# A change to a kernel

A Trainium2 kernel in raw Bass for eight cores. Each change is traced through the code before it is run; then its result is given, and at the end why.

## The inputs

From the reference program:

~~~python
D_MODEL = 1024
BATCH = 1
SEQ = 512
DEPTH = 1
MEM_LEN = 256
EPS = 1e-6
M_HEADS = 4
M_INNER = 2 * D_MODEL
M_HD = M_INNER // M_HEADS
M_CONV = 4
M_CHUNK = 128
A_HEADS = 8
A_QK = D_MODEL // 16
A_V = 2 * A_QK
A_WIDTH = A_HEADS * A_V
Q_BLOCK = 128
X_HEADS = 4
X_HD = D_MODEL // X_HEADS
X_WIDTH = X_HEADS * X_HD
REL_BUCKETS = 32
REL_MAX_DIST = 128
D_FF = 2816
N_BRANCH = 3
IN_SIZES = [M_INNER, M_INNER, M_HEADS, M_HEADS,
            A_HEADS * 2 * A_QK, A_HEADS * 2 * A_QK, A_WIDTH,
            X_WIDTH, N_BRANCH * D_MODEL]
IN_WIDTH = sum(IN_SIZES)
IN_SPLITS = [int(s) for s in np.cumsum(IN_SIZES)[:-1]]
kernel_name = 'hybrid_mlstm_diffattn_xattn_block'
~~~

The reference program's inputs, by name, type and shape, before any split over the cores:

~~~text
x: float32 [1, 512, 1024]
mem: float32 [1, 256, 1024]
positions: int32 [512]
rel_bias: float32 [32, 8]
ffn1_norm: float32 [1, 1024]
ffn1_w_gu: float32 [1, 1024, 5632]
ffn1_w_down: float32 [1, 2816, 1024]
mix_norm: float32 [1, 1024]
mem_norm: float32 [1, 1024]
w_in: float32 [1, 1024, 11272]
b_if: float32 [1, 8]
b_gate: float32 [1, 3072]
m_conv_w: float32 [1, 4, 2048]
m_conv_b: float32 [1, 2048]
m_wq: float32 [1, 4, 512, 512]
m_wk: float32 [1, 4, 512, 512]
m_wv: float32 [1, 4, 512, 512]
m_head_norm: float32 [1, 2048]
a_lam_q1: float32 [1, 64]
a_lam_k1: float32 [1, 64]
a_lam_q2: float32 [1, 64]
a_lam_k2: float32 [1, 64]
a_head_norm: float32 [1, 1024]
w_mem_kv: float32 [1, 1024, 2048]
w_branch_m: float32 [1, 2048, 1024]
w_branch_a: float32 [1, 1024, 1024]
w_branch_x: float32 [1, 1024, 1024]
w_out: float32 [1, 1024, 1024]
ffn2_norm: float32 [1, 1024]
ffn2_w_gu: float32 [1, 1024, 5632]
ffn2_w_down: float32 [1, 2816, 1024]
final_norm: float32 [1024]
~~~

## The kernel

This version passes the check below. Parts that the changes do not touch are left out, as marked.

~~~python
from contextlib import ExitStack
import numpy as np
import concourse.bass as bass
from concourse import mybir
F32 = mybir.dt.float32
F32R = mybir.dt.float32r
BF16 = mybir.dt.bfloat16
I32 = mybir.dt.int32
ALU = mybir.AluOpType
ACT = mybir.ActivationFunctionType
AX = mybir.AxisListType
CORES = 8
P = 128
S = 512
Q = S // CORES
OWN = slice(S - Q, S)
D = 1024
KD = D // P
NT = S // P
F = 2816
KF = F // P
COLS = 256
EPS = 1e-6
KB = 1024
MEM = 256
MT = MEM // P
M_HEADS = 4
M_INNER = 2 * D
M_HD = M_INNER // M_HEADS
MK = M_HD // P
XM = M_HEADS * MK
A_HEADS = 8
A_QK = 64
X_HEADS = 4
X_HD = D // X_HEADS
BUCKETS = 32
LAM_INIT = 0.2
M_SCALE = M_HD ** -0.5
A_SCALE = A_QK ** -0.5
X_SCALE = X_HD ** -0.5
HIDE = -1e30
KEYS4 = S // 4
QSTEP = 16
BSTEPS = Q // QSTEP
HALF = D // 2
C_XM, C_O, C_IF = 0, M_INNER, 2 * M_INNER
C_QA = C_IF + 2 * M_HEADS
C_KA, C_VA, C_QX, C_G = C_QA + D, C_QA + 2 * D, C_QA + 3 * D, C_QA + 4 * D
F_ROW = 32
GU = F // COLS
PARTS = ((0, 4), (4, 8), (8, GU))
LAST = len(PARTS) - 1
MEM_UNITS = (5, 6, 8, 9)
X_PARTS = ((0, 1), (1, 2), (2, 4), (4, 6), (6, 8))
AHEAD = 2
QA_HEAD = 2
GATE = {0: 0, 1: 1, 3: 2}
HI_SLOTS, HI_LATER = 3, 2
ROOT = {name: i + 1 for i, name in enumerate(("ffn1", "mem", "mix", "ffn2", "final"))}
def fill_blocks(h):
    if h + 1 < M_HEADS:
        return ("xm", 2 * (h + 1)), ("xm", 2 * (h + 1) + 1)
    return (("ka", 0), ("ka", 1)) if h + 1 == M_HEADS else (("ka", 2), ("ka", 3))
def next_fill(h):
    return fill_blocks(h + 1)[0] if h + 1 < M_HEADS else ("ka", 2)
def fill_shape(name):
    return name, f"w_{name[0]}", name[1], KD, COLS, True
def side_blocks(h):
    if h == QA_HEAD:
        return [(("qa", c), "w_qa", c, 2, D, False) for c in range(4)]
    return [(("g", GATE[h], c), "w_g", 4 * GATE[h] + c, 2, D, False) for c in range(4)]
def weight_blocks():
    order = []
    def split(name, tensor, index, kts=KD, cols=COLS):
        order.append((name, tensor, index, kts, cols, True))
    def plain(name, tensor, index, kts, cols):
        order.append((name, tensor, index, kts, cols, False))
# ... lines 78 to 92 left out
    for h in range(M_HEADS):
        if h:
            plain(("wv", h - 1), "wv", h - 1, MK, M_HD)
        f0, f1 = fill_blocks(h)
        order.append(fill_shape(f0))
        plain(("wq", h), "wq", h, MK, M_HD)
        for c in range(2):
            plain(("o", h, c), "w_o", 2 * h + c, 4, M_HD)
        plain(("wk", h), "wk", h, MK, M_HD)
        if h == 0:
            for c in range(4):
                plain(("xv", c), "w_xv", c, 4, 2 * X_HD)
        order.extend(side_blocks(h))
        order.append(fill_shape(f1))
    plain(("wv", M_HEADS - 1), "wv", M_HEADS - 1, MK, M_HD)
    for name in fill_blocks(M_HEADS):
        order.append(fill_shape(name))
    def values(half):
        for c in (2 * half, 2 * half + 1):
            plain(("va", c), "w_va", c, KD, COLS)
    def branch(name, lo, hi):
        for c in range(lo, hi):
            plain((name, c), f"w_{name}", c, 2, D)
# ... lines 116 to 130 left out
BLOCKS = weight_blocks()
NUMBER = {b[0]: n for n, b in enumerate(BLOCKS)}
SPLIT = [n for n, b in enumerate(BLOCKS) if b[5]]
SPLIT_NO = {n: i for i, n in enumerate(SPLIT)}
HALVED = [b[0] for b in BLOCKS if b[0][0] in ("down1", "xm", "ka")]
HALF_NO = {name: i for i, name in enumerate(HALVED)}
def hi_slots():
    held = [-1] * HI_SLOTS
    out = []
    for i, n in enumerate(SPLIT):
        later = i - SPLIT_NO[NUMBER[("if", 0)]] - 1
        slot = (later % HI_SLOTS) if later < 0 else later % HI_LATER
        out.append((slot, held[slot]))
        held[slot] = n
    return out
HI = hi_slots()
SLOTS = ([(144 + 8 * i, None) for i in range(4)] + [(136, ("up1", 3)), (192, ("if", 0))]
# ... lines 148 to 151 left out
def ring():
    held = [-1 if gate is None else NUMBER[gate] for _, gate in SLOTS]
    loads = [0] * len(SLOTS)
    out = []
    for n in range(len(BLOCKS)):
        slot = min((s for s in range(len(SLOTS)) if held[s] < n), key=lambda s: held[s])
        loads[slot] += 1 if n else 0
        out.append((slot, loads[slot], held[slot]))
        held[slot] = n
    return out
RING = ring()
TURNS = ["qx"] + [f"x{_h}" for _h in range(X_HEADS)]
# ... lines 164 to 166 left out
TURN = {n: i for i, n in enumerate(TURNS)}
ROWS = [n for n in TURNS if n[0] != "y" or n == "yx"]
ROW = {n: i for i, n in enumerate(ROWS)}
PAR = {}
# ... lines 171 to 175 left out
PAR_COLS = _col
C_IDENT, C_FOLD, C_MASK = 0, P, 2 * P
CONST_COLS = 2 * P + Q
def build(nc, t):
    with ExitStack() as ctx:
        build_in(nc, t, ctx)
def build_in(nc, t, ctx):
    def sem(name):
        return ctx.enter_context(nc.semaphore(name))
    base = -(-nc.sbuf_base // 64) * 64
    def at(name, kb, shape, dtype=F32):
        return nc.alloc_sbuf_tensor_at(name, shape, dtype, offset=base + int(kb * KB))
# ... lines 188 to 204 left out
    smalls = at("smalls", 116.5, [P, 64])
    eps_c = at("eps_c", 116.75, [P, 1])
    tokc = at("tokc", 116.8125, [P, NT, M_HEADS])
    lam4 = at("lam4", 118.625, [A_QK, 4])
# ... lines 209 to 253 left out
    xc = [at(f"xc{i}", (56.0625, 72.125)[i], [P, MK, S]) for i in range(2)]
    xm_tok = at("xm_tok", 80.125, [P, NT, M_HD])
    tok = [at(f"tok{i}", 96 + 2 * i, [P, HALF]) for i in range(2)]
    q_f = at("q_f", 100, [P, MK, Q])
# ... lines 258 to 286 left out
    ident_r = at("ident_r", 207, [P, P], F32R)
    fold = cst[:, C_FOLD:C_FOLD + P]
    stack = cst[:, C_FOLD:C_FOLD + Q]
    mask = cst[:, C_MASK:C_MASK + Q]
    bias_dram = nc.dram_tensor("bias_dram", [A_HEADS * 4, Q, KEYS4], F32, kind="Internal").ap()
    pair = [ctx.enter_context(nc.psum_tensor(f"pair{i}", [P, 2, S], F32)) for i in range(4)]
    def bank(b):
        return pair[b // 2][:, b % 2, :]
    def turned(b, tiles=MK):
        return bank(b)[:, 0:tiles * Q].rearrange("p (k q) -> p k q", q=Q)
    def pcol(name, k=0, n=1):
        return par[:, PAR[name][0] + k:PAR[name][0] + k + n]
    def half_rows(half):
        return slice(half * Q, (half + 1) * Q)
    def quarter(n):
        return slice(n * COLS, (n + 1) * COLS)
# ... lines 303 to 310 left out
    chain_d, chain_a = sem("chain_d"), sem("chain_a")
# ... lines 312 to 330 left out
    tok_made, y_tok_made, tok_turned, fm_made = sem("tok_made"), sem("y_tok_made"), sem("tok_turned"), sem("fm_made")
# ... lines 332 to 335 left out
    pv_ready, den_made = sem("pv_ready"), sem("den_made")
    y_sq_made, y_folded, rms_made = sem("y_sq_made"), sem("y_folded"), sem("rms_made")
    zeros_made, ka_made, xt2_summed, xt2_made = sem("zeros_made"), sem("ka_made"), sem("xt2_summed"), sem("xt2_made")
    a_scored, a_shifted, a_exp, a_mixed = sem("a_scored"), sem("a_shifted"), sem("a_exp"), sem("a_mixed")
# ... lines 340 to 352 left out
    def done(engine, name):
        engine.wait_ge(block_done, NUMBER[name] + 1)
    def tile_done(engine, name, j):
        if j == 0:
            engine.wait_ge(half_done, HALF_NO[name] + 1)
        else:
            done(engine, name)
# ... lines 360 to 383 left out
    def _(pool):
        pool.dma_start(pos_i[:, :], t["pos"]).then_inc(pos_loaded, 16)
        pool.dma_start(rb[:, :], t["rb"]).then_inc(pos_loaded, 16)
        pool.memset(ones[:, :], 1.0).then_inc(consts_made, 1)
        pool.memset(eps_c[:, :], EPS).then_inc(consts_made, 1)
        pool.memset(lamc[0:A_QK, :], 1.0).then_inc(consts_made, 1)
        pool.wait_ge(x_ready, KD)
# ... lines 391 to 421 left out
    def _(act):
        a = nc.scalar
        chain = [0]
        def link(ins):
            chain[0] += 1
            ins.then_inc(chain_a, 1)
            act.wait_ge(chain_a, chain[0])
        def hi(n):
            kts, cols = BLOCKS[n][3:5]
            slot, loads, _ = RING[n]
            i = SPLIT_NO[n]
            act.wait_ge(raw_loaded[slot], 16 * loads)
            hi_slot, before = HI[i]
            if before >= 0:
                act.wait_ge(block_done, before + 1)
            a.activation(w_hi[hi_slot][:, 0:kts * cols], w_raw[slot][:, 0:kts * cols], ACT.Copy)\
                .then_inc(hi_made, 1)
        def ahead(name):
            hi(SPLIT[SPLIT_NO[NUMBER[name]] + AHEAD])
        def hi_of(name):
            hi(NUMBER[name])
        def ln_table():
            link(a.activation(smalls[:, 49:50], eps_c[:, 0:1], ACT.Ln))
        def rsqrt_mean(count, out, ln, src, n):
            ln_table()
            act.wait_ge(norm_summed, count)
            link(a.activation(ln, src, ACT.Ln, bias=eps_c[:, 0:1], scale=1.0 / n))
            a.activation(out, ln, ACT.Exp, scale=-0.5).then_inc(root_made, 1)
        act.wait_ge(consts_made, 3)
        a.activation(smalls[:, 48:49], eps_c[:, 0:1], ACT.Square)
        act.wait_ge(gains_loaded, 16)
        def x_hi(k):
            for g, (k0, k1) in enumerate(X_PARTS):
                if k == k0:
                    act.wait_ge(x_loaded[g], 16)
            a.activation(h_hl[:, 0, k, :], xT[:, k, :], ACT.Copy, scale=pcol("ffn1_norm", k)).then_inc(x_hi_made, 1)
        for k in range(0, KD, 2):
            x_hi(k)
# ... lines 460 to 470 left out
        def bias_step(i):
            act.wait_ge(bias_summed, i + 1)
            if i:
                act.wait_ge(bias_stored, 64 * i)
            a.activation(bias_out[:, :], bank(7), ACT.Identity, bias=rb_base).then_inc(bias_made, 1)
        def mem_rows(n):
            act.wait_ge(mem_turned, n + 1)
            a.activation(mem_tok[:, n // 2, n % 2 * HALF:(n % 2 + 1) * HALF], bank(6), ACT.Copy).then_inc(mem_tok_made, 1)
        def gate_act(i):
            act.wait_ge(gate_scaled, i + 1)
            a.activation(gate_s[:, :, :], gate_s[:, :, :], ACT.Silu).then_inc(gate_made, 1)
        ahead(("gate1", 0))
        gate_act(0)
        for p, (lo, hi_) in enumerate(PARTS):
# ... lines 485 to 504 left out
            for m in range(KD):
                if m % 2 == 0:
                    ahead(("down1", p, m // 2))
                if p == LAST:
                    act.wait_ge(x_added, p * KD + m + 1)
                    a.activation(h_hl[:, 0, m, :], xT[:, m, :], ACT.Copy, scale=pcol("mix_norm", m)).then_inc(h_hi_made, 1)
                    if m >= 3:
                        act.wait_ge(mix_sq_added, m - 2)
# ... lines 513 to 518 left out
        def rows(name, src):
            i = ROW[name]
            if i >= 2:
                act.wait_ge(tok_turned, TURN[ROWS[i - 2]] + 1)
            a.activation(tok[i % 2][:, 0:src.shape[1]], src, ACT.Copy).then_inc(tok_made, 1)
        def tap3(x):
            h, e = divmod(x, MK)
            act.wait_ge(xm_made, x + 1)
            a.activation(xc[h % 2][:, e, :], xm_f[h % 2][:, e, 3:3 + S], ACT.Identity, bias=pcol("m_conv_b", x),
                         scale=pcol("m_conv_w", 16 * 3 + x)).then_inc(tap_made, 1)
        def silu(x):
            h, e = divmod(x, MK)
            act.wait_ge(conv_made, x + 1)
            a.activation(xc[h % 2][:, e, :], xc[h % 2][:, e, :], ACT.Silu).then_inc(silu_made, 1)
        def token_major(h, st):
            act.wait_ge(xt_turned, NT * h + st + 1)
            a.activation(xm_tok[:, st, :], bank(2), ACT.Copy).then_inc(xt_made, 1)
# ... lines 536 to 538 left out
        act.wait_ge(g_scaled, 1)
        a.activation(g_i[:, :], g_t[0:M_HEADS, :], ACT.Identity, bias=bif[:, 0:1])
        link(a.activation(g_f[:, :], g_t[F_ROW:F_ROW + M_HEADS, :], ACT.Copy))
        link(a.activation(g_f[:, :], g_f[:, :], ACT.Identity, bias=bif[:, 1:2]))
        link(a.activation(g_a[:, :], g_f[:, :], ACT.Abs))
        link(a.activation(g_a[:, :], g_a[:, :], ACT.Exp, scale=-1.0))
        a.activation(g_a[:, :], g_a[:, :], ACT.Ln, bias=ones[0:M_HEADS, 0:1]).then_inc(g_pre, 1)
        tap3(0)
        tap3(1)
        done(act, ("qx", 3))
        rows("qx", bank(3))
        tap3(2)
        act.wait_ge(g_rows_made, 1)
        a.activation(g_own[:, 1:3, :], g_own[:, 1:3, :], ACT.Exp).then_inc(g_em_made, 1)
        tap3(3)
        hi_of(("xm", 2))
        for h in range(2):
            done(act, ("xk", h))
            rows(f"x{h}", bank(3 - h % 2))
        silu(0)
        silu(1)
        for h in range(2, X_HEADS):
            done(act, ("xk", h))
            rows(f"x{h}", bank(3 - h % 2))
        act.wait_ge(w_arg, 1)
        a.activation(wT[:, :, :, :], wT[:, :, :, :], ACT.Exp).then_inc(w_made, 1)
        silu(2)
        silu(3)
        def x_exps():
            act.wait_ge(x_max, 1)
            for p in range(2):
                ins = a.activation(p_x[:, p, :], bank(3)[:, p * MEM:(p + 1) * MEM], ACT.Exp,
                                   bias=smalls[:, 18 + p:19 + p], scale=X_SCALE, accum_out=smalls[:, 20 + p:21 + p])
            ins.then_inc(x_exp, 1)
        def x_turns():
            act.wait_ge(x_turned, 1)
            a.activation(x_T[:, :, :, :].rearrange("p a b c -> p (a b c)"), bank(3), ACT.Copy).then_inc(x_T_made, 1)
        def pm_copy(n):
            act.wait_ge(pm_summed, n + 1)
            a.activation(pm[n // 2][:, n % 2 * 2:n % 2 * 2 + 2, :],
                         bank(2 + n % 2).rearrange("p (k c) -> p k c", k=2), ACT.Copy).then_inc(pm_made, 1)
        def head_sq(h):
            done(act, ("wv", h))
            act.wait_ge(den_made, h + 1)
            a.activation(junk[:, :], bank(3)[:, 0:COLS], ACT.Square, scale=smalls[:, 36:37],
                         accum_out=smalls[:, 40:41]).then_inc(y_sq_made, 1)
        def head_rms(h):
            act.wait_ge(y_folded, h + 1)
            link(a.activation(smalls[:, 41:42], bank(7)[:, 386:387], ACT.Ln, bias=eps_c[:, 0:1], scale=1.0 / M_HD))
            a.activation(smalls[:, 42:43], smalls[:, 41:42], ACT.Exp, scale=-0.5).then_inc(rms_made, 1)
        for h in range(M_HEADS):
            f0, f1 = fill_blocks(h)
            more = h + 1 < M_HEADS
            x0 = MK * (h + 1)
            def after_tile(f, j):
                if more:
                    tap3(x0 + 2 * f + j)
            if h:
                act.wait_ge(pv_ready, h)
                rows(f"p{h - 1}", bank(6)[:, COLS:])
            after_tile(0, 0)
            if h:
                head_sq(h - 1)
            if more:
                silu(x0)
            after_tile(0, 1)
            if h:
                head_rms(h - 1)
            else:
                x_exps()
            done(act, ("wq", h))
            rows(f"q{h}", bank(5)[:, 0:COLS])
            if more:
                silu(x0 + 1)
            done(act, ("o", h, 1))
            if h:
                act.wait_ge(y_tok_made, h)
            a.activation(o_f[:, :], bank(4)[:, 0:COLS], ACT.Sigmoid).then_inc(o_made, 1)
            if h == 0:
                x_turns()
                for n in range(4):
                    pm_copy(n)
            token_major(h, 0)
            done(act, ("wk", h))
            rows(f"k{h}", bank(5)[:, 0:COLS])
            token_major(h, 1)
            if h == 0:
                done(act, ("xv", 3))
                rows("yx", bank(3))
            hi_of(f1)
            token_major(h, 2)
            if h == QA_HEAD:
                done(act, ("qa", 3))
                rows("qa", bank(4))
            else:
                act.wait_ge(g_added, GATE[h] + 1)
                a.activation(g_sig[:, GATE[h], :], g_sig[:, GATE[h], :], ACT.Sigmoid).then_inc(g_sig_made, 1)
            hi_of(next_fill(h))
            after_tile(1, 0)
            token_major(h, 3)
            act.wait_ge(scored, h + 1)
            a.activation(s_row[:, :], bank(6)[:, 0:COLS], ACT.Copy).then_inc(s_row_made, 1)
            if more:
                silu(x0 + 2)
            after_tile(1, 1)
            if more:
                silu(x0 + 3)
        def exps(e):
            act.wait_ge(a_shifted, e + 1)
            a.activation(probs[e % 2][:, :], probs[e % 2][:, :], ACT.Exp, bias=smalls[:, 8 + e % 2:9 + e % 2],
                         scale=A_SCALE, accum_out=smalls[:, 10 + e % 2:11 + e % 2]).then_inc(a_exp, 1)
        def x_tok_copy(i):
            act.wait_ge(xt2_summed, i + 1)
            st, c = divmod(i, 2)
            a.activation(x_tok[:, st, c * HALF:(c + 1) * HALF], bank(2 - i % 2 * 2), ACT.Copy,
                         scale=r_tok[:, st:st + 1]).then_inc(xt2_made, 1)
        def xa_copy(n):
            act.wait_ge(xa_summed, n + 1)
            half, p = divmod(n, 4)
            a.activation(xa[half][:, 2 * p:2 * p + 2, :, :],
                         bank(1 - n % 2).rearrange("p (k h q) -> p k h q", k=2, q=Q), ACT.Copy).then_inc(xa_made, 1)
        def a_rms(half):
            done(act, ("va", 2 * half + 1))
            sq2, ln2 = smalls[:, 24 + 2 * half:26 + 2 * half], smalls[:, 56 + 2 * half:58 + 2 * half]
            for j in range(2):
                ins = a.activation(junk[:, j * P:(j + 1) * P], bank(4 + half)[:, j * P:(j + 1) * P], ACT.Square,
                                   accum_out=sq2[:, j:j + 1])
                if j:
                    link(ins)
            link(a.activation(ln2, sq2, ACT.Ln, bias=eps_c[:, 0:1], scale=1.0 / P))
            a.activation(smalls[:, 28 + 2 * half:30 + 2 * half], ln2, ACT.Exp, scale=-0.5).then_inc(a_r_made, 1)
        act.wait_ge(pv_ready, M_HEADS)
        rows(f"p{M_HEADS - 1}", bank(6)[:, COLS:])
        hi_of(("ka", 3))
        head_sq(M_HEADS - 1)
        head_rms(M_HEADS - 1)
        exps(0)
        exps(1)
# ... lines 677 to 693 left out
        def mg_copy(n):
            act.wait_ge(mg_turned, n + 1)
            a.activation(mg[:, 4 * n:4 * n + 4, :], turned(6 + n), ACT.Copy).then_inc(mg_made, 1)
        def rms(first, out):
            for n in range(2):
                act.wait_ge(x2_made, first + n + 1)
                a.activation(m_t[:, quarter(n)], xo[:, quarter(n)], ACT.Square,
                             accum_out=smalls[:, 43 + n:44 + n]).then_inc(x2_sq_made, 1)
            ln_table()
            act.wait_ge(x2_folded, first // 2 + 1)
            link(a.activation(smalls[:, 45:46], bank(7)[:, 386:387], ACT.Ln, bias=eps_c[:, 0:1], scale=1.0 / D))
            a.activation(out, smalls[:, 45:46], ACT.Exp, scale=-0.5).then_inc(root_made, 1)
        mg_copy(0)
        mg_copy(1)
        rms(0, smalls[:, 46:47])
        act.wait_ge(root_made, ROOT["ffn2"])
        def act2_copy(i):
            act.wait_ge(act2_turned, i + 1)
            a.activation(act2_T[:, 2 * i:2 * i + 2, :], turned(2 + i % 2, 2), ACT.Copy).then_inc(act2_ready, 1)
        for i in range(GU + 1):
            if i < GU:
                done(act, ("gu2", i, 1))
                if i >= 2:
                    act.wait_ge(act2_made, i - 1)
                a.activation(gs2[i % 2][:, :], bank(i % 2)[:, 0:P], ACT.Silu, scale=smalls[:, 46:47])\
                    .then_inc(g2_silu, 1)
            if i:
# ... lines 721 to 723 left out
    def _(dve):
        v = nc.vector
        chain = [0]
        def link(ins):
            chain[0] += 1
            ins.then_inc(chain_d, 1)
            dve.wait_ge(chain_d, chain[0])
        def lo(n):
            kts, cols = BLOCKS[n][3:5]
            slot, i = RING[n][0], SPLIT_NO[n]
            dve.wait_ge(hi_made, i + 1)
            w = slice(0, kts * cols)
            v.tensor_tensor(w_lo[slot][:, w], w_raw[slot][:, w], w_hi[HI[i][0]][:, w].bitcast(F32), ALU.subtract)\
                .then_inc(lo_made, 1)
        def ahead(name):
            lo(SPLIT[SPLIT_NO[NUMBER[name]] + AHEAD])
        def lo_of(name):
            lo(NUMBER[name])
        def cols_bc(cols, tiles):
            return cols.unsqueeze(2).to_broadcast([P, tiles, Q])
# ... lines 744 to 779 left out
        def bias_step(i):
            if i >= 2:
                dve.wait_ge(bias_summed, i - 1)
            v.tensor_tensor(past[i % 2][:, :, :],
                            pq_s[:, i * QSTEP:(i + 1) * QSTEP].unsqueeze(2).to_broadcast([P, QSTEP, KEYS4]),
                            pk_s[:, :].unsqueeze(1).to_broadcast([P, QSTEP, KEYS4]), ALU.is_ge).then_inc(past_made, 1)
        def x_lo(k0, k1):
            for k in range(k0, k1):
                dve.wait_ge(x_hi_made, k + 1)
                v.scalar_tensor_tensor(out=h_hl[:, 1, k, :], in0=xT[:, k, :], scalar=pcol("ffn1_norm", k),
                                       in1=h_hl[:, 0, k, :].bitcast(F32), op0=ALU.mult, op1=ALU.subtract)\
                    .then_inc(x_ready, 1)
        def first_part(k):
            w = slice(k * COLS, (k + 2) * COLS)
            last = k + 2 == KD
            dve.wait_ge(hi_made if last else first_hi, 1 if last else k // 2 + 1)
            v.tensor_tensor(w_lo[RING[0][0]][:, w], w_raw[RING[0][0]][:, w], w_hi[HI[0][0]][:, w].bitcast(F32),
                            ALU.subtract).then_inc(lo_made if last else first_lo, 1)
        def scale_gate(i):
            done(dve, ("gate1", i))
            if i:
                dve.wait_ge(act_made, i)
            v.tensor_tensor(gate_s[:, :, :], pair[0][:, :, :], r_both, ALU.mult).then_inc(gate_scaled, 1)
# ... lines 803 to 817 left out
        def add_square(m):
            dve.wait_ge(mix_sq_made, m + 1)
            if m > 1:
                dve.wait_ge(mix_sq_added, m - 1)
            v.tensor_tensor(sq_sum[:, :], sq_sum[:, :], sqb[m % 2][:, :], ALU.add).then_inc(mix_sq_added, 1)
# ... lines 823 to 880 left out
        def xm_copy(x):
            h, e = divmod(x, MK)
            tile_done(dve, ("xm", x // 2), x % 2)
            v.tensor_tensor(xm_f[h % 2][:, e, 3:3 + S], bank(x % 2), valid[:, :], ALU.mult).then_inc(xm_made, 1)
        def taps(x):
            h, e = divmod(x, MK)
            dve.wait_ge(tap_made, x + 1)
            for tap in range(3):
                ins = v.scalar_tensor_tensor(out=xc[h % 2][:, e, :], in0=xm_f[h % 2][:, e, tap:tap + S],
                                             scalar=pcol("m_conv_w", 16 * tap + x), in1=xc[h % 2][:, e, :],
                                             op0=ALU.mult, op1=ALU.add)
                if tap < 2:
                    link(ins)
            ins.then_inc(conv_made, 1)
        def turned_copy(name, dst, b=7, tiles=MK):
            dve.wait_ge(tok_turned, TURN[name] + 1)
            v.tensor_copy(dst, turned(b, tiles)).then_inc(fm_made, 1)
# ... lines 898 to 904 left out
        link(v.scalar_tensor_tensor(out=g_a[:, :], in0=g_f[:, :], scalar=0.0, in1=g_a[:, :], op0=ALU.min,
                                    op1=ALU.subtract))
# ... lines 907 to 944 left out
        def x_softmax():
            dve.wait_ge(x_scored, 1)
            link(v.tensor_reduce(smalls[:, 16:18], bank(3).rearrange("p (a m) -> p a m", a=2), AX.X, ALU.max))
            v.tensor_scalar(smalls[:, 18:20], smalls[:, 16:18], -X_SCALE, None, ALU.mult).then_inc(x_max, 1)
            dve.wait_ge(x_exp, 1)
            link(v.reciprocal(smalls[:, 22:24], smalls[:, 20:22]))
            for p in range(2):
                ins = v.tensor_scalar(x_mix[:, p, :], ident, smalls[:, 22 + p:23 + p], None, ALU.mult)
            ins.then_inc(x_mixed, 1)
        def yx_copy():
            dve.wait_ge(tok_turned, TURN["yx"] + 1)
            for p in range(2):
                ins = v.tensor_copy(yx[:, 4 * p:4 * p + 4, :].rearrange("p (a j) q -> p j a q", a=2),
                                    bank(7)[:, p * MEM:(p + 1) * MEM].rearrange("p (j a q) -> p j a q", j=2, a=2))
            ins.then_inc(fm_made, 1)
        def pv_copy(h):
            dve.wait_ge(pv_ready, h + 1)
            den, d = bank(7)[:, 384:385], smalls[:, 38:39]
            link(v.scalar_tensor_tensor(out=d, in0=den, scalar=-1.0, in1=em_c[:, h:h + 1], op0=ALU.mult, op1=ALU.max))
            link(v.tensor_tensor(d, den, d, ALU.max))
            v.reciprocal(smalls[:, 36:37], d).then_inc(den_made, 1)
            turned_copy(f"p{h}", pv_f[:, :, :])
        def y_tok(h):
            dve.wait_ge(o_made, h + 1)
            dve.wait_ge(rms_made, h + 1)
            rr = smalls[:, 37:38]
            link(v.tensor_tensor(rr, smalls[:, 36:37], smalls[:, 42:43], ALU.mult))
            v.scalar_tensor_tensor(out=y_t[:, :], in0=bank(3)[:, 0:COLS], scalar=rr, in1=o_f[:, :], op0=ALU.mult,
                                   op1=ALU.mult).then_inc(y_tok_made, 1)
        def y_m(h):
            dve.wait_ge(tok_turned, TURN[f"y{h}"] + 1)
            v.tensor_tensor(ym[:, MK * h:MK * (h + 1), :], turned(7), cols_bc(pcol("m_head_norm", MK * h, MK), MK),
                            ALU.mult).then_inc(fm_made, 1)
        def qa_copy():
            dve.wait_ge(zeros_made, 1)
            dve.wait_ge(tok_turned, TURN["qa"] + 1)
            for half in range(2):
                r = half_rows(half)
                ins = v.tensor_copy(qa_bd[r, :, r], turned(7, A_HEADS)[r])
            ins.then_inc(fm_made, 1)
        def ka_copy(e):
            tile_done(dve, ("ka", e // 2), e % 2)
            v.tensor_tensor(ka[e][:, :], bank(e % 2), mix_rinv[:, :], ALU.mult).then_inc(ka_made, 1)
        for h in range(M_HEADS):
            f0, f1 = fill_blocks(h)
            more = h + 1 < M_HEADS
            x0 = MK * (h + 1)
            if h:
                pv_copy(h - 1)
            else:
                turned_copy("x2", qk_x[:, 2, :, :], tiles=KD)
                turned_copy("x3", qk_x[:, 3, :, :], tiles=KD)
            if more:
                xm_copy(x0)
                taps(x0)
                xm_copy(x0 + 1)
            else:
                ka_copy(0)
                ka_copy(1)
            if h == 0:
                x_softmax()
            if h:
                y_tok(h - 1)
            if more:
                taps(x0 + 1)
            turned_copy(f"q{h}", q_f[:, :, :])
            if h:
                y_m(h - 1)
            turned_copy(f"k{h}", qk_f[:, :, :])
            lo_of(f1)
            if h == 0:
                yx_copy()
            if h != QA_HEAD:
                if h == 0:
                    dve.wait_ge(bg_loaded, 32)
                b = GATE[h]
                done(dve, ("g", b, 3))
                v.tensor_tensor(g_sig[:, b, :], bank(4), g_sig[:, b, :], ALU.add).then_inc(g_added, 1)
            lo_of(next_fill(h))
            if h == QA_HEAD:
                qa_copy()
            if more:
                xm_copy(x0 + 2)
                taps(x0 + 2)
            else:
                ka_copy(2)
            dve.wait_ge(s_turned, h + 1)
            if h == 0:
                dve.wait_ge(w_made, 1)
            for half in range(2):
                st = slice(2 * half, 2 * half + 2)
                keys = bank(6)[:, COLS:].rearrange("p (j a q) -> p a j q", a=2, q=Q)[:, half]
                ins = v.scalar_tensor_tensor(out=s_w[:, st, :], in0=keys, scalar=M_SCALE, in1=wT[:, h, st, :],
                                             op0=ALU.mult, op1=ALU.mult)
            ins.then_inc(sw_made, 1)
            if more:
                xm_copy(x0 + 3)
                taps(x0 + 3)
            else:
                ka_copy(3)
        def shift(e):
            dve.wait_ge(a_scored, e + 1)
            dve.wait_ge(bias_loaded[e % 4], 32 * (e // 4 + 1))
            if e >= 2:
                dve.wait_ge(a_turned, e - 1)
            top = smalls[:, 12 + e % 2:13 + e % 2]
            link(v.tensor_tensor_reduce(probs[e % 2][:, :], bank(4 + e % 2), bias_sb[e % 4][:, :], 1.0, HIDE * 10,
                                        ALU.add, ALU.max, top))
            v.tensor_scalar(smalls[:, 8 + e % 2:9 + e % 2], top, -A_SCALE, None, ALU.mult).then_inc(a_shifted, 1)
        def mix(e):
            dve.wait_ge(a_exp, e + 1)
            r = smalls[:, 14 + e % 2:15 + e % 2]
            link(v.reciprocal(r, smalls[:, 10 + e % 2:11 + e % 2]))
            link(v.tensor_tensor(r, r, lamc[:, :], ALU.mult))
            v.tensor_scalar(probs[e % 2][:, :], probs[e % 2][:, :], r, None, ALU.mult).then_inc(a_mixed, 1)
        def a_sum(e):
            dve.wait_ge(a_turned, e + 1)
            two = bank(6 + e % 2).rearrange("p (k a q) -> p k a q", a=2, q=Q)
            v.tensor_reduce(a_T[e // 4][:, :, e % 4, :], two.rearrange("p k a q -> p k q a"), AX.X, ALU.add)\
                .then_inc(a_T_made, 1)
        def a_norm(half):
            dve.wait_ge(a_r_made, half + 1)
            rr = smalls[:, 28 + 2 * half:30 + 2 * half].unsqueeze(2).to_broadcast([P, 2, P])
            v.tensor_tensor(a_row[half][:, :].rearrange("p (j c) -> p j c", c=P),
                            bank(4 + half)[:, 0:COLS].rearrange("p (j c) -> p j c", c=P), rr, ALU.mult)\
                .then_inc(a_row_made, 1)
        def ya_copy(half):
            dve.wait_ge(ya_turned, half + 1)
            v.tensor_tensor(ya[:, 4 * half:4 * half + 4, :], turned(6 + half),
                            cols_bc(par[:, PAR_COLS + 4 * half:PAR_COLS + 4 * half + 4], 4), ALU.mult)\
                .then_inc(ya_made, 1)
# ... lines 1076 to 1080 left out
        shift(1)
        y_tok(M_HEADS - 1)
        mix(0)
        mix(1)
# ... lines 1085 to 1140 left out
    def _(pe):
        mm = nc.tensor.matmul
        def take(name):
            n = NUMBER[name]
            kts, cols = BLOCKS[n][3:5]
            slot, i = RING[n][0], SPLIT_NO[n]
            pe.wait_ge(lo_made, i + 1)
            return (w_hi[HI[i][0]][:, 0:kts * cols].rearrange("p (k c) -> p k c", c=cols),
                    w_lo[slot][:, 0:kts * cols].rearrange("p (k c) -> p k c", c=cols))
        def product(out, wh, wl, xh, xl, first, last):
            mm(out, wh, xh, start=first, stop=False)
            mm(out, wh, xl, start=False, stop=False)
            return mm(out, wl, xh, start=False, stop=last)
        def own(name, out, x, k0=0, first=True, last=True, heads=None):
            n = NUMBER[name]
            kts, cols = BLOCKS[n][3:5]
            slot, loads, _ = RING[n]
            pe.wait_ge(raw_loaded[slot], 16 * loads)
            w = w_raw[slot][:, 0:kts * cols].rearrange("p (k h c) -> p k h c", k=kts, h=2)
            for k in range(kts):
                for half in range(2):
                    tile = x(k0 + k) if heads is None else x[:, k, heads + half, :]
                    ins = mm(out[half_rows(half), :], tile, w[:, k, half, :], start=first and k == 0,
                             stop=last and k == kts - 1, tile_position=(0, half * Q))
            ins.then_inc(block_done, 1)
        def h_tile(k):
            return h_own[:, k, :]
# ... lines 1168 to 1195 left out
        def tile_of(name, j, out, x_hl, late=None, ready=None):
            wh, wl = take(name)
            kts = BLOCKS[NUMBER[name]][3]
            c = slice(j * P, (j + 1) * P)
            for k in range(kts):
                if late and k == kts - 3:
                    late()
                if ready:
                    ready(k)
                ins = product(out, wh[:, k, c], wl[:, k, c], x_hl[:, 0, k, :], x_hl[:, 1, k, :], k == 0, k == kts - 1)
            ins.then_inc(block_done if j else half_done, 1)
        def both_tiles(name, ready):
            wh, wl = take(name)
            kts = BLOCKS[NUMBER[name]][3]
            for k in range(kts):
                ready(k)
                for j in range(2):
                    c = slice(j * P, (j + 1) * P)
                    ins = product(bank(4 + j), wh[:, k, c], wl[:, k, c], act_hl[:, 0, k, :], act_hl[:, 1, k, :], k == 0,
                                  k == kts - 1)
                    if k == kts - 1:
                        ins.then_inc(block_done if j else half_done, 1)
        def mem_turn(n):
            if n == 0:
                pe.wait_ge(mem_f_made, KD)
            else:
                pe.wait_ge(mem_tok_made, n)
            pe.wait_ge(x_added, KD * (1 if n < 2 else 2))
            for j in range(4):
                ins = nc.tensor.transpose(bank(6)[:, j * P:(j + 1) * P],
                                          mem_f[:, n % 2 * 4 + j, n // 2 * P:(n // 2 + 1) * P], ident)
            ins.then_inc(mem_turned, 1)
        pe.wait_ge(consts_made, 3)
        def bias_step(i):
            pe.wait_ge(past_made, i + 1)
            if i:
                pe.wait_ge(bias_made, i)
            for j in range(4):
                for part in range(3):
                    ins = mm(bank(7)[j * 32:(j + 1) * 32, :], step_b[part][:, :],
                             past[i % 2][:, 4 * j:4 * j + 4, :].rearrange("p q c -> p (q c)"), start=part == 0,
                             stop=part == 2, tile_position=(0, 32 * j))
            ins.then_inc(bias_summed, 1)
        def gate_block(i):
            if i:
                pe.wait_ge(gate_scaled, i)
                all_tokens(("gate1", i), [pair[0][:, j, :] for j in range(2)], h_hl)
# ... lines 1243 to 1252 left out
        def x_sum():
            pe.wait_ge(sq_added, 1)
            mm(bank(4), ones[:, :], sq[:, 0, :], start=True, stop=True).then_inc(norm_summed, 1)
        for p, (lo, hi) in enumerate(PARTS):
            for i in range(lo, hi):
# ... lines 1258 to 1260 left out
                if i == 0:
                    pe.wait_ge(pos_made, 1)
                    mm(bank(6), sign_row[:, :], pos_r[:, :], start=True, stop=True).then_inc(pos_spread, 1)
                elif i < BSTEPS:
                    bias_step(i - 1)
                if i == 2:
                    pe.wait_ge(mem_sq_added, 1)
                    mm(bank(5)[:, 0:MEM], ones[:, :], mem_sq[:, 0, :], start=True, stop=True).then_inc(norm_summed, 1)
                if i in MEM_UNITS:
                    mem_turn(MEM_UNITS.index(i))
# ... lines 1271 to 1274 left out
            def act_tile(k):
                pe.wait_ge(act_ready, lo + k // 2 + 1)
# ... lines 1277 to 1290 left out
        def xm_tile(x, late=None):
            if x < 2:
                pe.wait_ge(gate_scaled, GU)
            else:
                pe.wait_ge(xm_made, x - 1)
            tile_of(("xm", x // 2), x % 2, bank(x % 2), h_hl, late)
        def ka_tile(e, late=None):
            c, j = divmod(e, 2)
            if c:
                pe.wait_ge(ka_made, e - 1)
            else:
                pe.wait_ge(xm_made, XM - 1 + j)
            tile_of(("ka", c), j, bank(j), h_hl, late)
        pe.wait_ge(x_added, KD * LAST + 5)
        all_tokens(("if", 0), [bank(4)], h_hl, (h_ready, 0))
        pe.wait_ge(mix_sq_added, KD - 1)
        mm(bank(2), ones[:, :], sq_sum[:, :], start=True, stop=True).then_inc(norm_summed, 1)
        pe.wait_ge(x_added, KD * len(PARTS))
        for k in range(KD):
            half, j = k % 2, k // 2
            ins = mm(bank(6)[half_rows(half), j * P:(j + 1) * P], xT[:, k, OWN], ident, start=True, stop=True,
                     tile_position=(0, half * Q))
        ins.then_inc(xo_turned, 1)
# ... lines 1314 to 1316 left out
        for j in range(2):
            ins = mm(bank(6)[:, j:j + 1], lam4[:, 2 * j:2 * j + 1].to_broadcast([A_QK, P]), lam4[:, 2 * j + 1:2 * j + 2],
                     start=True, stop=True)
        ins.then_inc(lam_summed, 1)
        xm_tile(1)
# ... lines 1322 to 1327 left out
        def xk_block(h):
            if h == 0:
                pe.wait_ge(fm_made, TURN["qx"] + 1)
            elif h == 1:
                pe.wait_ge(root_made, ROOT["mix"])
            else:
                pe.wait_ge(tok_made, ROW[f"x{h - 2}"] + 1)
            own(("xk", h), bank(3 - h % 2), lambda k: q_x[:, 2 * h + k, :])
# ... lines 1336 to 1342 left out
        for st in range(NT):
            ins = mm(bank(6)[:, NT * M_HEADS + st:NT * M_HEADS + st + 1], mix_rinv[0:1, st * P:(st + 1) * P],
                     ones[0:1, 0:1], start=True, stop=True)
        ins.then_inc(g_turned, 1)
        turn("x0")
# ... lines 1348 to 1352 left out
        for h in range(M_HEADS):
            mm(bank(6)[:, h * Q:(h + 1) * Q], ident[0:M_HEADS, h:h + 1].to_broadcast([M_HEADS, P]), g_own[:, 0, :],
               start=True, stop=True)
        mm(bank(5)[:, 0:M_HEADS], g_own[:, 1:3, :].rearrange("h c q -> h (c q)"), ident[0:M_HEADS, 0:M_HEADS],
           start=True, stop=True).then_inc(g_spread, 1)
        def x_scores():
            pe.wait_ge(fm_made, TURN["x3"] + 1)
            pe.wait_ge(tok_made, ROW["x3"] + 1)
            for p in range(2):
                for k in range(KD):
                    for half in range(2):
                        ins = mm(bank(3)[half_rows(half), p * MEM:(p + 1) * MEM], qk_x[:, 2 * p + half, k, :],
                                 mem_f[:, k, :], start=k == 0, stop=k == KD - 1, tile_position=(0, half * Q))
            ins.then_inc(x_scored, 1)
        def x_turn():
            pe.wait_ge(x_mixed, 1)
            for p in range(2):
                for i in range(MT):
                    c0 = (p * MT + i) * P
                    ins = mm(bank(3)[:, c0:c0 + P], p_x[:, p, i * P:(i + 1) * P], x_mix[:, p, :], start=True, stop=True)
            ins.then_inc(x_turned, 1)
        def pm_sum(n):
            if n == 0:
                pe.wait_ge(x_T_made, 1)
                pe.wait_ge(mem_tok_made, 4)
            if n >= 2:
                pe.wait_ge(pm_made, n - 1)
            for j in range(2):
                k = 2 * n + j
                for i in range(MT):
                    ins = mm(bank(2 + n % 2)[:, j * COLS:(j + 1) * COLS], mem_tok[:, i, k * P:(k + 1) * P],
                             x_T[:, :, i, :], start=i == 0, stop=i == MT - 1)
            ins.then_inc(pm_summed, 1)
        def xv_block(c):
            p, k0 = c // 2, c % 2 * 4
            pe.wait_ge(pm_made, 4)
            n = NUMBER[("xv", c)]
            slot, loads, _ = RING[n]
            pe.wait_ge(raw_loaded[slot], 16 * loads)
            w = w_raw[slot][:, :].rearrange("p (k h c) -> p k h c", k=4, h=2)
            for k in range(4):
                for half in range(2):
                    e = 2 * p + half
                    ins = mm(bank(3)[half_rows(half), p * X_HD:(p + 1) * X_HD], pm[k0 // 4][:, k, e * Q:(e + 1) * Q],
                             w[:, k, half, :], start=k0 + k == 0, stop=k0 + k == KD - 1, tile_position=(0, half * Q))
            ins.then_inc(block_done, 1)
        def token_major(h, st):
            n = NT * h + st
            if n:
                pe.wait_ge(xt_made, n)
            for e in range(MK):
                ins = nc.tensor.transpose(bank(2)[:, e * P:(e + 1) * P],
                                          xm_f[h % 2][:, e, 3 + st * P:3 + (st + 1) * P], ident)
            ins.then_inc(xt_turned, 1)
        def head_num(h):
            if h == 0:
                pe.wait_ge(tok_made, ROW["yx"] + 1)
            pe.wait_ge(fm_made, TURN[f"p{h}"] + 1)
            own(("wv", h), bank(3)[:, 0:COLS], lambda k: pv_f[:, k, :])
        def head_fold(h):
            pe.wait_ge(y_sq_made, h + 1)
            mm(bank(7)[:, 386:387], fold, smalls[:, 40:41], start=True, stop=True).then_inc(y_folded, 1)
        for h in range(M_HEADS):
            def fill_tile(f, j, late=None):
                if h + 1 < M_HEADS:
                    xm_tile(MK * (h + 1) + 2 * f + j, late)
                else:
                    ka_tile(2 * f + j, late)
            fill_tile(0, 0, lambda: turn(f"p{h - 1}" if h else "x2"))
            if h:
                head_num(h - 1)
            else:
                turn("x3")
            fill_tile(0, 1)
            if h:
                head_fold(h - 1)
            else:
                x_scores()
            pe.wait_ge(silu_made, MK * (h + 1))
            if h == 0:
                pe.wait_ge(w_arg, 1)
            own(("wq", h), bank(5)[:, 0:COLS], lambda k: xc[h % 2][:, k, OWN])
            if h and h - 1 != QA_HEAD:
                pe.wait_ge(g_sig_made, h)
            own(("o", h, 0), bank(4)[:, 0:COLS], h_tile, 0, True, False)
            if h == 0:
                x_turn()
            turn(f"q{h}")
            own(("o", h, 1), bank(4)[:, 0:COLS], h_tile, 4, False, True)
            if h == 0:
                for n in range(4):
                    pm_sum(n)
                pe.wait_ge(pm_made, 3)
            token_major(h, 0)
            pe.wait_ge(fm_made, TURN[f"q{h}"] + 1)
            own(("wk", h), bank(5)[:, 0:COLS], lambda k: q_f[:, k, :])
            if h:
                turn(f"y{h - 1}")
            token_major(h, 1)
            if h == 0:
                for c in range(4):
                    xv_block(c)
            pe.wait_ge(o_made, h + 1)
            for c, b in enumerate(side_blocks(h)):
                if c == 2:
                    turn(f"k{h}")
                    token_major(h, 2)
                if c == 3 and h == 0:
                    turn("yx")
# ... lines 1462 to 1465 left out
            for k in range(MK):
                for half in range(2):
                    ins = mm(bank(6)[half_rows(half), 0:COLS], qk_f[:, k, :],
                             xc[h % 2][:, k, half * COLS:(half + 1) * COLS], start=k == 0, stop=k == MK - 1,
                             tile_position=(0, half * Q))
            ins.then_inc(scored, 1)
            def turn_scores():
                pe.wait_ge(s_row_made, h + 1)
                for j in range(2):
                    ins = nc.tensor.transpose(bank(6)[:, COLS + j * P:COLS + (j + 1) * P], s_row[:, j * P:(j + 1) * P],
                                              ident)
                ins.then_inc(s_turned, 1)
# ... lines 1478 to 1481 left out
            for st in range(NT):
                x_rows = xm_tok[:, st, :].rearrange("p (j a c) -> p a j c", a=2, c=P)
                for half in range(2):
                    mm(pv[half_rows(half), :, :], s_w[:, st, :], x_rows[:, half], start=st == 0, stop=st == NT - 1,
                       tile_position=(0, half * Q))
            for st in range(NT):
                for half in range(2):
                    ins = mm(bank(7)[half_rows(half), 384:385], s_w[:, st, :], ones[:, 0:1], start=st == 0,
                             stop=st == NT - 1, tile_position=(0, half * Q))
            ins.then_inc(pv_ready, 1)
        def scores(e):
            pe.wait_ge(ka_made, e + 1)
            if e == 0:
                pe.wait_ge(fm_made, TURN["qa"] + 1)
                pe.wait_ge(g_sig_made, 3)
            if e >= 2:
                pe.wait_ge(a_shifted, e - 1)
            mm(bank(4 + e % 2), qa_bd[:, e, :], ka[e][:, :], start=True, stop=True).then_inc(a_scored, 1)
        def turn_probs(e):
            pe.wait_ge(a_mixed, e + 1)
            if e >= 2:
                pe.wait_ge(a_T_made, e - 1)
            elif e == 1:
                pe.wait_ge(fm_made, TURN[f"y{M_HEADS - 1}"] + 1)
            for k in range(NT):
                ins = nc.tensor.transpose(bank(6 + e % 2)[:, k * P:(k + 1) * P], probs[e % 2][:, k * P:(k + 1) * P], ident)
            ins.then_inc(a_turned, 1)
        def turn_x(i):
            st, c = divmod(i, 2)
            if i >= 2:
                pe.wait_ge(xt2_made, i - 1)
            elif i == 1:
                pe.wait_ge(ka_made, 7)
            for j in range(4):
                for part in range(2):
                    ins = mm(bank(2 - i % 2 * 2)[:, j * P:(j + 1) * P],
                             h_hl[:, part, 4 * c + j, st * P:(st + 1) * P], ident_r[:, :], start=part == 0, stop=part == 1)
            ins.then_inc(xt2_summed, 1)
        def mix_x(n):
# ... lines 1521 to 1526 left out
            for j in range(2):
                k = 2 * p + j
                for st in range(NT):
                    ins = mm(bank(1 - n % 2)[:, j * COLS:(j + 1) * COLS], x_tok[:, st, k * P:(k + 1) * P],
                             a_T[half][:, st, :, :].rearrange("p h q -> p (h q)"), start=st == 0, stop=st == NT - 1)
            ins.then_inc(xa_summed, 1)
        def va_block(half, j):
            pe.wait_ge(xa_made, 4 * half + 4)
            pe.wait_ge(a_shifted, 7 + half)
            own(("va", 2 * half + j), bank(4 + half)[:, j * P:(j + 1) * P], xa[half], heads=2 * j)
        def turn_heads(half):
            pe.wait_ge(a_row_made, half + 1)
            pe.wait_ge(a_T_made, A_HEADS)
            for j in range(2):
                ins = nc.tensor.transpose(bank(6 + half)[:, j * P:(j + 1) * P], a_row[half][:, j * P:(j + 1) * P], ident)
            ins.then_inc(ya_turned, 1)
        def bm_block(m):
            if m == 0:
                pe.wait_ge(y_tok_made, M_HEADS)
            elif m == 6:
                pe.wait_ge(fm_made, TURN[f"y{M_HEADS - 1}"] + 1)
            own(("bm", m), bank(3), lambda k: ym[:, k, :], 2 * m, m == 0, m == 7)
        def bx_block(c):
            own(("bx", c), bank(2), lambda k: yx[:, k, :], 2 * c, c == 0, c == 3)
# ... lines 1551 to 1605 left out
        def turn_rows(b, src, n):
            for j in range(2):
                c = n * COLS + j * P
                ins = nc.tensor.transpose(bank(b)[:, j * P:(j + 1) * P], src[:, c:c + P], ident)
            return ins
# ... lines 1611 to 1620 left out
        def fold_x(first):
            pe.wait_ge(x2_sq_made, first + 2)
            for n in range(2):
                ins = mm(bank(7)[:, 386:387], fold, smalls[:, 43 + n:44 + n], start=n == 0, stop=n == 1)
            ins.then_inc(x2_folded, 1)
        def turn_act(i):
            pe.wait_ge(act2_made, i + 1)
            if i >= 2:
                pe.wait_ge(act2_ready, i - 1)
            nc.tensor.transpose(bank(2 + i % 2)[:, 0:P], act2[i % 2][:, :], ident).then_inc(act2_turned, 1)
# ... lines 1631 to 1646 left out
def column_blocks(w, cols):
    rows, n = w.shape
    return np.ascontiguousarray(w.reshape(rows // P, P, n // cols, cols).transpose(2, 1, 0, 3))
def halved(w):
    rows, n = w.shape
    return w.reshape(rows, n // (2 * P), 2, P).transpose(0, 2, 1, 3).reshape(rows, n)
def own_blocks(w, kts):
    rows, n = w.shape
    return np.ascontiguousarray(w.reshape(-1, kts, P, n).transpose(0, 2, 1, 3))
def head_blocks(w):
    return np.concatenate([own_blocks(halved(x), MK) for x in w])
def feature_major(a):
    return np.ascontiguousarray(a.T.reshape(-1, P, a.shape[0]).transpose(1, 0, 2))
def bucket_starts():
    n = np.arange(1, 256)
    large = 16 + (np.log(np.maximum(n, 1) / np.float32(16)) / np.log(128 / 16) * 16).astype(np.int32)
    bucket = np.where(n < 16, n, np.minimum(large, BUCKETS - 1))
    first = [0.5] + [float(n[np.argmax(bucket >= b)]) for b in range(1, BUCKETS)]
    return np.tile(np.array(first, np.float32), 4).reshape(P, 1)
def constants():
    slot, q = np.arange(P)[:, None], np.arange(Q)[None, :]
    eye, own = np.eye(P, dtype=np.float32), np.eye(Q, dtype=np.float32)
    hidden = np.where(slot <= P - Q + q, 0.0, HIDE).astype(np.float32)
    return np.concatenate([eye, np.tile(own, (2, 2)), hidden], axis=1)
def layer_arrays(a):
# ... lines 1672 to 1675 left out
    gu2 = a["ffn2_w_gu"].reshape(D, 2, GU, 2, P).transpose(0, 2, 3, 1, 4).reshape(D, GU, 2 * COLS)
    w_o = w_in[:, C_O:C_IF].reshape(D, M_HEADS, M_HD)
    w_g = w_in[:, C_G:].reshape(D, 3, D)
    out = {
# ... lines 1680 to 1706 left out
    before = np.concatenate([rb[0:1], rb[:-1]])
    first = np.tile(np.repeat(rb[0], 4), 4).reshape(P, 1)
    out["rb"] = np.concatenate([np.tile(rb, (4, 1)), np.tile(before, (4, 1)), first, bucket_starts()], axis=1)
    return {n: np.ascontiguousarray(x) for n, x in out.items()}
def core_arrays(a, core):
    def rotated(x):
        return np.roll(x, -Q * (core + 1), axis=0)
    valid = (np.arange(S) >= S - Q * (core + 1)).astype(np.float32)
    return {"xT": feature_major(rotated(a["x"])), "pos": rotated(a["positions"]).reshape(1, S),
            "valid": np.ascontiguousarray(np.tile(valid, (P, 1)))}
def kernel(**inputs):
# ... lines 1718 to 1727 left out
    t = {name: nc.dram_tensor(f"in_{name}", x.shape, _mybir.dt.from_np(x.dtype), kind="ExternalInput").ap()
         for name, x in maps[0].items()}
    t["out"] = nc.dram_tensor("out", (Q, D), F32, kind="ExternalOutput").ap()
# ... lines 1731 to 1735 left out
~~~

## The check

Each version is built for the chip and then run in the instruction-level simulator with its race detector on. The run must end, and the outputs must be finite and agree with the reference within bounds. A version can fail by a data race, a semaphore race, a deadlock, NaN or inf, wrong values, a read of memory that it has not written, or a refusal by the build. The simulator fills memory that was never written with NaN and refuses most reads of bytes that still belong to an earlier tile.

## Change 1, to the kernel above

~~~diff
--- before.py
+++ after.py
@@ -602,12 +602,12 @@
             if more:
                 silu(x0)
             after_tile(0, 1)
-            if h:
-                head_rms(h - 1)
-            else:
+            if h == 0:
                 x_exps()
             done(act, ("wq", h))
             rows(f"q{h}", bank(5)[:, 0:COLS])
+            if h:
+                head_rms(h - 1)
             if more:
                 silu(x0 + 1)
             done(act, ("o", h, 1))
@@ -1003,12 +1003,11 @@
                 ka_copy(1)
             if h == 0:
                 x_softmax()
-            if h:
-                y_tok(h - 1)
             if more:
                 taps(x0 + 1)
             turned_copy(f"q{h}", q_f[:, :, :])
             if h:
+                y_tok(h - 1)
                 y_m(h - 1)
             turned_copy(f"k{h}", qk_f[:, :, :])
             lo_of(f1)
~~~

### Trace

1. Hunks in order.
 - ACT head loop, hunk 1: for h≥1, `head_rms(h - 1)` leaves the place before `done(act, ("wq", h))`. It reads `bank(7)[:, 386:387]`, writes `smalls` 41 and 42, and increments `rms_made`. `x_exps()` stays for h = 0.
 - Same hunk: `head_rms(h - 1)` now follows `rows(f"q{h}", bank(5)[:, 0:COLS])`, which increments `tok_made`.
 - DVE head loop: `y_tok(h - 1)` moves from before `taps(x0 + 1)` to after `turned_copy(f"q{h}", ...)`. It reads `bank(3)`, `o_f` and `smalls` 36 and 42, and writes `smalls` 37 and `y_t`.

2. Does the ACT move create a cycle? Take h = 1. PE runs `head_fold(0)` (waits `y_sq_made` ≥ 1), then `own(("wq", 1))`, `own(("o", 1, 0))`, `turn("q1")`, `own(("o", 1, 1))`. ACT passes `head_sq(0)`, silu(4), the tap and `done wq`, and then does `rows("q1")`. `head_rms(0)` needs `y_folded` ≥ 1, and PE's fold precedes wq in program order, so that value is already there. ACT goes on to silu(5), which needs `conv_made` 6 from DVE's `taps(5)`. That now has no `y_tok` in front of it. No cycle here.

3. Does the DVE move create one? `turned_copy("q1")` needs `turn("q1")`, which follows `rows("q1")`. Then `y_tok(0)` waits `o_made` ≥ 1 (head 0) and `rms_made` ≥ 1. ACT's `act.wait_ge(y_tok_made, 1)` stands before head 1's sigmoid, after `head_rms(0)` and silu(5). PE waits for y0 only in the later turn; `turn` is partly left out. For h = 3, `more` is false: `ka_copy(0)`, `ka_copy(1)`, the q3 copy, then `y_tok(2)`, with ACT's `rows("q3")` and `head_rms(2)` free of them. The chain runs forward on every trip.

4. Are the operands of the later `y_tok` still intact? `o_f` is rewritten only after `act.wait_ge(y_tok_made, h)`, so head 0's gate survives for h = 1. `bank(3)` is next written by `head_num(h)`, whose `fm_made` wait for p{h} comes from a DVE copy after `y_tok(h - 1)`. `smalls` 36 is rewritten by `pv_copy(h)`, later on the DVE queue and, through `pv_ready`, after this head's y work. `smalls` 42 is rewritten in the next trip, after `y_tok_made`. The order of `fm_made` increments is still q, y, k. All of these hold.

5. What about bank 7, which `head_rms` reads? In the old order ACT issues the Ln read, `link` waits on `chain_a` for its completion, the Exp follows, and only then does `rows("q1")` raise `tok_made`. PE's `turn("q1")` needs that row copy and writes the columns that `turned_copy` reads as `turned(7)`: bank 7, columns 0 to 255. So the old `tok_made` increment also carried "the read of column 386 is finished".

6. In the new order `rows("q1")` increments `tok_made` first and the Ln read of `bank(7)[:, 386:387]` comes afterwards. Once PE has finished `own(("o", 1, 0))` it may transpose into bank 7. Does any printed wait join the two? `rms_made` is waited for in `y_tok` on DVE, and `y_tok(0)` itself follows the q1 copy, so it comes after `turn("q1")`. `y_tok_made` is later still. PE's waits between `head_fold` and `turn` are `silu_made` ≥ 4(h+1) and, at h = 1 and 2, `g_sig_made`. `silu_made` 8 at h = 1 was raised in the trip before, and `g_sig_made` 1 as well. None covers the new read. The body of `turn` is partly left out and not guessed at.

7. Do disjoint columns save it? Column 386 lies at byte 1544 and the transposed tiles end at byte 1024, both inside one 2 KiB bank, on all partitions. The Trainium skill's PSUM page says that TensorE writing while ScalarE reads one bank and quadrant is a collision whichever bytes they touch. The value at column 386 would survive, but the access pair is unordered.

8. The same pair recurs: h = 2 with q2 and `head_rms(1)`, h = 3 with q3 and `head_rms(2)`. DVE's `turned_copy` of q{h} reads bank 7 beside ACT's read too, also with no edge. The final `head_rms(M_HEADS - 1)` is unmoved, and y3's transpose depends on it through `y_tok`.

9. Weighing: deadlock and stale operands close in steps 2 to 4. The open fault is the bank 7 conflict between ACT's Ln read and PE's transpose of q{h}, first at h = 1. PE's o block takes time, so the overlap is possible rather than certain, but no printed semaphore orders the pair. The forecast is a race report on that PSUM bank; the main doubt is the unseen part of `turn`.

Verdict before the run: it fails with a data race (chance of passing: 27 in 100).

### Result

The version failed with a data race.

~~~text
PsumBankConflict: PSUM bank conflict (core 0): PE WRITE(pair3) and the earlier Activation READ(pair3) both use PSUM bank 7, partitions 0-31, and nothing orders them: the earlier instruction is Activation instruction #172 and engine PE is only synchronized with Activation instructions through #171.
Prior Instruction I-968 : ACT Activation wait:S[y_folded]>=1 out=[dt.float32@smalls_66_set+41:[[64, 128], [1, 1]]] in=[dt.float32@pair3_set+898:[[1024, 128], [1, 1]], dt.float32@eps_c_67_set:[[1, 128], [1, 1]], 0.001953125, 0] func=ActivationFunctionType.Ln  update:S[chain_a]++1
Current Instruction I-4627 :  PE Matmult wait:S[fm_made]>=9 out=[dt.float32@pair3_set+512:[[1024, 128], [1, 128]]] in=[dt.float32@cst_62_set:[[320, 128], [1, 128]], dt.float32@tok1_121_set:[[512, 128], [1, 128]]] start_tensor_calc=True stop_tensor_calc=True is_transpose=True tile_size=(128, 128) tile_position=(0, 0) 
~~~

## Trying a fix

Steps 5 to 8 found this. Activation #172, I-968, reads pair3+898, bank 7 column 386; I-4627 transposes tok1 into pair3+512, column 0. Synchronization through #171 stops short of that Ln. PE must await `rms_made` ≥ h before each q turn, covering all three recurrences.

~~~diff
--- before.py
+++ after.py
@@ -1437,4 +1437,6 @@
             if h == 0:
                 x_turn()
+            if h:
+                pe.wait_ge(rms_made, h)
             turn(f"q{h}")
             own(("o", h, 1), bank(4)[:, 0:COLS], h_tile, 4, False, True)
~~~

The Exp that raises `rms_made` to h follows the linked Ln of head h-1, so the bank 7 read ends before PE transposes q{h}. No cycle appears: `head_fold` and wq already precede the wait on PE, and `head_rms` needs nothing later. DVE's q copy inherits the order through `tok_turned`. The moved `y_tok` keeps its operands by the later waits. The remaining risk lies in left-out lines or a hidden second conflict. Chance of passing: 91 in 100.

The patched version passed the check.

The run confirms that PE waiting for `rms_made` ≥ h before q's transpose cures the reported race; the patched version was not run on a chip. The wait also covers the Exp, slightly more than the bank needs. It orders q's transpose after `head_rms` again, as the code before the change did, but keeps both moves. "each q turn", "all three recurrences": q0's turn has no such wait; h = 1, 2 and 3 are three occurrences, two of them recurrences.

## Why change 1 failed

The deciding rule, in the detector's report and the Trainium skill's PSUM page, is bank × quadrant, not address. Before the change the Ln's `link` completed before `rows(f"q{h}", ...)` could raise `tok_made`, and that protected the transpose. On a chip, harm needs the accesses to overlap: PSUM_COLLISION and wrong read data.

The trace in hindsight. Step 6 decided it, and step 7 supplied the bank rule.
- Steps 2 and 3: "silu(4)", "silu(5)", "`conv_made` 6 from DVE's `taps(5)`". At h = 1, `x0 = MK * (h + 1)` = 8, so these are silu(8), silu(9), and `conv_made` 10 from `taps(9)`. The no-cycle argument survives.
- Step 6: "PE's waits between `head_fold` and `turn` are `silu_made` ... and ... `g_sig_made`". `own` also waits on `raw_loaded`, which gives no edge from the Ln.

Step 5's claims that `turn` waits for the row copy and which columns it writes rested on the left-out body. The message agrees with them: PE is synchronized through #171, likely the row copy just before the Ln, and the reported transpose writes bank 7 from column 0. The message settles the doubt about `turn`: its `fm_made` wait gives no edge. In the patched version step 8's DVE read comes after the Ln, since `turned_copy` waits on `tok_turned`, which is likely raised by the transpose that now waits for `rms_made`.

To carry over. When a PSUM read is moved past the instruction whose semaphore releases the next writer of that bank, check whether that increment had also covered the read. Compare whole banks and quadrants, not columns.
